# A change to a kernel

A Trainium2 kernel in Tile. Each change is traced through the code before it is run; then its result is given, and at the end why.

## The reference

~~~python
import jax, jax.numpy as jnp
from jax import lax
import numpy as np
D_MODEL = 1024
BATCH = 1
SEQ = 1024
DEPTH = 1
DEC_BATCH = 8
DEC_SEQ = 1
PAST_LEN = 8192
PAGE_SIZE = 128
D_A = D_MODEL
CHUNK = 128
N_GROUPS_A = D_A // CHUNK
GD_A = D_A // N_GROUPS_A
D_B = D_MODEL
POOL_WINDOWS = (2, 4, 8, 16)
N_GROUPS_B = len(POOL_WINDOWS)
GD_B = D_B // N_GROUPS_B
POOL_BUF = max(POOL_WINDOWS) - 1
PLE_DIM = 256
EPS = 1e-6
SPLITS = (D_A, 2 * D_A, 3 * D_A, 3 * D_A + D_B, 3 * D_A + 2 * D_B, 3 * D_A + 2 * D_B + D_MODEL)
D_IN = 3 * D_A + 2 * D_B + 2 * D_MODEL
kernel_name = "gated_chunk_gmlp_pool_hybrid_step"
def _rmsnorm(x, g):
    x32 = x.astype(jnp.float32)
    r = x32 * lax.rsqrt(jnp.mean(x32 * x32, axis=-1, keepdims=True) + EPS)
    return (r * g.astype(jnp.float32)).astype(x.dtype)
def _layernorm(x, g, b):
    x32 = x.astype(jnp.float32)
    mu = jnp.mean(x32, axis=-1, keepdims=True)
    xc = x32 - mu
    r = xc * lax.rsqrt(jnp.mean(xc * xc, axis=-1, keepdims=True) + EPS)
    return (r * g.astype(jnp.float32) + b.astype(jnp.float32)).astype(x.dtype)
def _chunk_spatial_mix(vn, w_s, b_s):
    bn, L, _ = vn.shape
    pad = (-L) % CHUNK
    vp = jnp.pad(vn, ((0, 0), (0, pad), (0, 0)))
    nc = (L + pad) // CHUNK
    vp = vp.reshape(bn, nc, CHUNK, N_GROUPS_A, GD_A)
    w = jnp.tril(w_s)
    s = jnp.einsum('hts,bcshd->bcthd', w, vp) + jnp.transpose(b_s)[None, None, :, :, None]
    return s.reshape(bn, nc * CHUNK, D_A)[:, :L]
def _pool_branch(xb, prev, pos0, w_lin, scale):
    bn, L, _ = xb.shape
    ext = jnp.concatenate([prev, xb], axis=1)
    e32 = ext.astype(jnp.float32)
    cs = jnp.concatenate([jnp.zeros_like(e32[:, :1]), jnp.cumsum(e32, axis=1)], axis=1)
    pos = pos0 + jnp.arange(L, dtype=jnp.int32)
    x32 = xb.astype(jnp.float32)
    outs = []
    for g, w in enumerate(POOL_WINDOWS):
        sl = slice(g * GD_B, (g + 1) * GD_B)
        win_sum = (cs[:, POOL_BUF + 1:POOL_BUF + 1 + L, sl]
                   - cs[:, POOL_BUF + 1 - w:POOL_BUF + 1 - w + L, sl])
        cnt = jnp.minimum(pos + 1, w).astype(jnp.float32)[None, :, None]
        outs.append(win_sum / cnt - x32[..., sl])
    pooled = jnp.stack(outs, axis=2).astype(xb.dtype)
    mixed = jnp.einsum('blgc,gcd->blgd', pooled, w_lin).reshape(bn, L, D_B) * scale
    return mixed, ext[:, -POOL_BUF:]
def _layer(h, p, prev_pool, pos0, pre_g, w_in, ln_g, ln_b, w_s, b_s, w_pool, pool_scale,
           w_pa, w_pb, w_out, post_g, w_ple, w_pg, ple_in_g, ple_out_g):
    L = h.shape[1]
    xn = _rmsnorm(h, pre_g)
    proj = jnp.einsum('bld,de->ble', xn, w_in)
    u, v, z_a, x_b, z_b, g_a, g_b = jnp.split(proj, SPLITS, axis=-1)
    u = jax.nn.gelu(u)
    vn = _layernorm(jax.nn.gelu(v), ln_g, ln_b)
    y_a = u * _chunk_spatial_mix(vn, w_s, b_s) * jax.nn.silu(z_a)
    pooled, new_pool = _pool_branch(x_b, prev_pool, pos0, w_pool, pool_scale)
    y_b = pooled * jax.nn.silu(z_b)
    m = (jax.nn.sigmoid(g_a) * jnp.einsum('ble,ed->bld', y_a, w_pa)
         + jax.nn.sigmoid(g_b) * jnp.einsum('ble,ed->bld', y_b, w_pb))
    h = h + _rmsnorm(jnp.einsum('bld,de->ble', m, w_out), post_g)
    e = jnp.einsum('blp,pd->bld', p, w_ple)
    gate = jax.nn.sigmoid(jnp.einsum('bld,de->ble', _rmsnorm(h, ple_in_g), w_pg))
    h = h + _rmsnorm(gate * e, ple_out_g)
    start = ((L - 1) // CHUNK) * CHUNK
    return h, vn[:, start:], new_pool
def setup_inputs(seed: int = 0) -> dict:
    key = jax.random.key(seed)
    ks = jax.random.split(key, 32)
    f32 = jnp.float32
    nrm = lambda k, shape, s: jax.random.normal(k, shape, f32) * s
    return {
        "x_prompt": nrm(ks[0], (BATCH, SEQ, D_MODEL), 1.0),
        "x_sample": nrm(ks[1], (DEC_BATCH, DEC_SEQ, D_MODEL), 1.0),
        "state_pool": nrm(ks[2], (DEPTH, DEC_BATCH, POOL_BUF, D_B), 1.0),
        "p_prompt": nrm(ks[3], (DEPTH, BATCH, SEQ, PLE_DIM), 1.0),
        "p_sample": nrm(ks[4], (DEPTH, DEC_BATCH, DEC_SEQ, PLE_DIM), 1.0),
        "pre_g": 1.0 + nrm(ks[5], (DEPTH, D_MODEL), 0.02),
        "w_in": nrm(ks[6], (DEPTH, D_MODEL, D_IN), D_MODEL ** -0.5),
        "ln_g": 1.0 + nrm(ks[7], (DEPTH, D_A), 0.02),
        "ln_b": nrm(ks[8], (DEPTH, D_A), 0.02),
        "w_s": nrm(ks[9], (DEPTH, N_GROUPS_A, CHUNK, CHUNK), CHUNK ** -0.5),
        "b_s": 1.0 + nrm(ks[10], (DEPTH, N_GROUPS_A, CHUNK), 0.02),
        "w_pool": nrm(ks[11], (DEPTH, N_GROUPS_B, GD_B, GD_B), GD_B ** -0.5),
        "pool_scale": 1.0 + nrm(ks[12], (DEPTH, D_B), 0.02),
        "w_pa": nrm(ks[13], (DEPTH, D_A, D_MODEL), D_A ** -0.5),
        "w_pb": nrm(ks[14], (DEPTH, D_B, D_MODEL), D_B ** -0.5),
        "w_out": nrm(ks[15], (DEPTH, D_MODEL, D_MODEL), D_MODEL ** -0.5),
        "post_g": 1.0 + nrm(ks[16], (DEPTH, D_MODEL), 0.02),
        "w_ple": nrm(ks[17], (DEPTH, PLE_DIM, D_MODEL), PLE_DIM ** -0.5),
        "w_pg": nrm(ks[18], (DEPTH, D_MODEL, D_MODEL), D_MODEL ** -0.5),
        "ple_in_g": 1.0 + nrm(ks[19], (DEPTH, D_MODEL), 0.02),
        "ple_out_g": 1.0 + nrm(ks[20], (DEPTH, D_MODEL), 0.02),
    }
def reference(x_prompt, x_sample, state_pool, p_prompt, p_sample, pre_g, w_in, ln_g, ln_b,
              w_s, b_s, w_pool, pool_scale, w_pa, w_pb, w_out, post_g, w_ple, w_pg,
              ple_in_g, ple_out_g):
    hp, hs = x_prompt, x_sample
    pv_list, pp_list, sv_list, sp_list = [], [], [], []
    for i in range(DEPTH):
        lw = (pre_g[i], w_in[i], ln_g[i], ln_b[i], w_s[i], b_s[i], w_pool[i], pool_scale[i],
              w_pa[i], w_pb[i], w_out[i], post_g[i], w_ple[i], w_pg[i], ple_in_g[i], ple_out_g[i])
        zero_prev = jnp.zeros((hp.shape[0], POOL_BUF, D_B), hp.dtype)
        hp, pv, pp = _layer(hp, p_prompt[i], zero_prev, 0, *lw)
        hs, sv, sp = _layer(hs, p_sample[i], state_pool[i], PAST_LEN, *lw)
        pv_list.append(pv); pp_list.append(pp); sv_list.append(sv); sp_list.append(sp)
    prompt_chunk_v = jnp.stack(pv_list)
    prompt_pool = jnp.stack(pp_list)
    sample_chunk_v = jnp.stack(sv_list)
    sample_pool = jnp.stack(sp_list)
    return (hp, hs, prompt_chunk_v, prompt_pool, sample_chunk_v, sample_pool)
_drawn_inputs = setup_inputs
def setup_inputs(seed=0):
    import zlib
    import numpy as np
    out = dict(_drawn_inputs(seed))
    spreads = {}
    factors = {'ln_g': 8.01,
     'ln_b': 8.462,
     'b_s': 33.898,
     'pool_scale': 23.579,
     'post_g': 13.128,
     'ple_in_g': 29.597,
     'ple_out_g': 19.795}
    for name, (base, spread) in spreads.items():
        noise = np.random.default_rng([zlib.crc32(name.encode()), seed]).standard_normal(out[name].shape)
        drawn = base * np.exp(spread * noise) if base else spread * noise
        out[name] = __import__('jax').numpy.asarray(drawn.astype(out[name].dtype))
    for name, factor in factors.items():
        out[name] = (out[name] * factor).astype(out[name].dtype)
    return out
~~~

## The kernel

This version passes the check below. Parts that the changes do not touch are left out, as marked.

~~~python
from contextlib import ExitStack
import concourse.bass as bass
import concourse.tile as tile
from concourse import mybir
from concourse._compat import with_exitstack
from concourse.masks import make_identity
F32 = mybir.dt.float32
F32R = mybir.dt.float32r
BF16 = mybir.dt.bfloat16
AF = mybir.ActivationFunctionType
ALU = mybir.AluOpType
P = 128
D = 1024
NB = D // P
SEQ = 1024
NS = 8
T = SEQ + NS
HALF = 512
QUART = 256
WIDE = T - HALF
QT = WIDE // 2
EPS = 1e-6
POOL_BUF = 15
FAST = (1, 1, 0, 1)
SIDES = (0, 1, 0, 0, 0, 1, 0, 0)
EARLY = 40.0
WE = 1
PUSH = {'hs': -4.0, 'norm': -5.0, 'half': 0.0, 'cut': -1.0, 'e': 2.0, 'we': -2.0, 'vw': -9.0, 'p': 3.0, 'out': 3.0, 'sub': 3.0, 'tok': 1.0}
WARM = 9
EDGES = 3
HEAD = 7
SCRIPT = (('r', 0), ('n',), ('r', 1), ('p',), ('y',), ('r', 2), ('r', 3), ('x', 0), ('x', 1), ('b',), ('t',), ('r', 4), ('e', 2, 0), ('r', 5), ('e', 2, 1), ('e', 3, 0), ('m',), ('e', 3, 1), ('s',), ('r', 6))
MERGED = ((0, 'P1'), (1, 'P1'), (0, 'P2'), (1, 'P2'), (2, 'P1'), (2, 'P2'), (0, 'P7'), (0, 'P6'), (1, 'P7'), (1, 'P6'), (0, 'P5'), (0, 'P3'), (1, 'P5'), (1, 'P3'), (2, 'P7'), (2, 'P6'), (0, 'P4'), (1, 'P4'), (2, 'P5'), (2, 'P3'), (2, 'P4'))
LOADS = (('s',), ('w', 1), ('x', 4), ('x', 5), ('x', 6), ('x', 7), ('p',), ('q',))
HASTE = 8.0
TURNS = ((6, 8, 15), (14, 15, 18), (20, 28, 30), (27, 32, 36))
# ... lines 37 to 42 stand in the diff
WINDOWS = (2, 4, 8, 16)
PLE = 256
SLOTS = 46
AHEAD = 3
U0, V0, ZA0, XB0, ZB0, GA0, GB0 = (i * D for i in range(7))
class Op:
    def __init__(self, engine, seq, at, fixed):
        self.engine, self.seq, self.at, self.fixed = engine, seq, at, fixed
        self.calls, self.spent, self.busy, self.moved, self.table = [], [], 0.0, 0.0, 0
        self.before, self.after, self.names, self.fresh = set(), [], set(), set()
        self.late, self.ready, self.waits, self.patience = None, 0.0, 0, Planner.PATIENCE
        self.push = 0.0
class View:
    STEPS = ("rearrange", "bitcast", "unsqueeze", "to_broadcast")
    def __init__(self, name, model, steps=()):
        self.name, self.model, self.steps = name, model, steps
    def __getitem__(self, index):
        return View(self.name, self.model[index], (*self.steps, lambda ap: ap[index]))
    def __getattr__(self, method):
        if method not in View.STEPS:
            return getattr(self.model, method)
        def step(*args, **kwargs):
            return View(self.name, getattr(self.model, method)(*args, **kwargs),
                        (*self.steps, lambda ap: getattr(ap, method)(*args, **kwargs)))
        return step
    @property
    def tensor(self):
        return self
    def on(self, ap):
        for step in self.steps:
            ap = step(ap)
        return ap
class Wide:
    def __init__(self, tiles):
        self.tiles = tiles
    def __getitem__(self, index):
        _, q, *rest = index
        if isinstance(q, int):
            return self.tiles[q][(slice(None), *rest)]
        return Wide([t[(slice(None), *rest)] for t in self.tiles])
    @staticmethod
    def piece(a, q):
        if isinstance(a, Wide):
# ... lines 86 to 92 left out
class Planner:
# ... lines 94 to 118 left out
    def space(self, ap):
        dims, start = list(ap.ap), ap.offset
        if bass.MemoryType.DRAM in str(ap.space):
            row = ap.tensor.shape[-1]
            first, start = divmod(start, row)
            rows = sum(s // row * (n - 1) for s, n in dims if s >= row)
            return (ap.tensor.name, first, first + rows + 1,
                    ((start, start + sum(s * (n - 1) for s, n in dims if s < row) + 1),))
        row, parts = dims[0]
        first, start = divmod(start, row)
# ... lines 129 to 136 left out
        return ap.tensor.name, first, first + parts, tuple(pieces)
# ... lines 138 to 155 left out
    def touch(self, op, ap, writes):
        space, keep = self.space(ap), []
        whole = self.tags.get(space[0]) == "acc"
        for o, s, w in self.seen.get(space[0], ()):
# ... lines 160 to 165 left out
            keep.append((o, s, w))
# ... lines 167 to 184 left out
    def take(self, engine, method, args, kwargs):
# ... lines 186 to 199 left out
        else:
            op = Op(engine, len(self.ops), self.clock, self.fixed)
            op.patience, op.push = self.patience, self.push
            self.ops.append(op)
        self.open = (group, op) if engine == "tensor" else None
        op.calls.append((method, args, kwargs))
        op.spent.append(op.busy)
# ... lines 207 to 225 left out
    def wanted(self):
        for tag, most in self.queues.items():
            live = []
            for name in [n for n in self.users if self.tags.get(n) == tag]:
                first = next(iter(self.users[name]))
                if len(live) == most:
                    over = [(max(o.seq for o in self.users[n]), n) for n in live]
                    old = min(x for x in over if x[0] < first.seq)[1]
# ... lines 234 to 236 left out
                live.append(name)
        for op in self.ops:
            op.waits = len(op.before)
            op.fresh = {n for n in op.names if self.tags.get(n) == "slot"}
            for o in op.before:
                o.after.append(op)
        for op in reversed(self.ops):
            took = op.busy + (op.lands + op.moved / self.RATE if op.moved else self.SEEN.get(op.engine, 0))
            ends = [o.late - took for o in op.after] + ([op.at] if op.engine == "tensor" else [])
            op.late = min(ends, default=min(op.at + 30.0, self.clock + 12.0))
        for op in self.ops:
            op.late -= op.push
    def order(self):
# ... lines 250 to 254 left out
        last = dict.fromkeys(left, ((0, 0), 0.0))
# ... lines 256 to 259 left out
        for o in self.ops:
            if not o.waits:
                ready[o.engine].append(o)
        def soonest(o):
            t = max(free[o.engine], o.ready)
            if not o.fixed:
                lead = self.LOAD if o.moved and o.fresh else self.LEAD
                t = max(t, min(o.late - lead, o.at) + slip)
# ... lines 268 to 275 left out
        def rank(o):
# ... lines 277 to 280 left out
            return min(o.late, o.at + o.patience) + (3.0 if o.table and o.table != table else 0)
        while done < len(self.ops):
            best = None
            for e in self.ENGINES:
# ... lines 285 to 288 left out
                if could:
                    now = min(t for t, _ in could)
                    o = min((o for t, o in could if t <= now + 1e-9), key=lambda o: (rank(o), o.seq))
                    soon = [(t, u) for t, u in could if now < t < now + o.busy and u.late + slip <= t
                            and t + u.busy + self.SPARED < o.late + slip]
# ... lines 294 to 302 left out
            if fixed[e]:
                fixed[e].pop()
            could = [r for r in row if r[0] <= now + 1e-9]
            for name in sorted(o.fresh):
                r = could.pop(0 if o.fixed else -1)
# ... lines 308 to 316 left out
            if o.moved:
                pipe = max(pipe, end) + o.moved / (self.RATE if end > 26 else 0.41)
                end = pipe + o.lands
                rings[e].append(end)
# ... lines 321 to 324 left out
            for spent, call in zip(o.spent, o.calls):
                key = (0, o.seq) if o.fixed else (1, now + spent)
                calls.append((key, done, e, call))
            for a in o.after:
                a.ready = max(a.ready, end if o.moved or a.engine == e else end + self.SEEN[e])
                a.waits -= 1
                if not a.waits:
                    ready[a.engine].append(a)
            for name in o.names:
                if name in left:
                    left[name] -= 1
                    last[name] = max(last[name][0], key), max(last[name][1], end)
                    if not left[name]:
                        row.append((max(last[name][1] + 0.3, key[1] if key[0] else 0.0), self.place[name]))
# ... lines 339 to 355 left out
):
# ... lines 357 to 361 left out
    accp = ctx.enter_context(tc.tile_pool(name="accp", bufs=1, space=bass.MemoryType.PSUM))
    bankp = ctx.enter_context(tc.tile_pool(name="bankp", bufs=2, space=bass.MemoryType.PSUM))
    plan = Planner(nc, SLOTS, {"bank": 2})
# ... lines 365 to 382 left out
    def banks(i):
        return one if i == 2 else [acc[i][:, q] for q in range(2)]
    def bank(name):
        n_name[0] += 1
        return plan.tile(bankp.tile([P, 512], F32, tag="bank", name=f"{name}_{n_name[0]}"), "bank")
    acc = [Wide([plan.tile(accp.tile([P, 512], F32, tag=f"acc{i}{q}", name=f"acc{i}{q}"), "acc") for q in range(2)])
           for i in range(2)]
    one = [plan.tile(accp.tile([P, 512], F32, tag=f"one{i}", name=f"one{i}"), "acc") for i in range(2)]
    for i, w in enumerate(acc):
# ... lines 392 to 422 left out
    def gather(parts, part, n=P):
# ... lines 424 to 428 left out
        parts.append(part)
# ... lines 430 to 444 left out
    def quarter(kp, j):
        both = big[:, 2 * kp : 2 * kp + 2, :].rearrange("p a t -> p (a t)")
        return (both[:, 2 * HALF :] if j else both[:, : 2 * HALF]).rearrange("p (k t) -> p k t", k=2)
# ... lines 448 to 478 left out
    class Stored(Operand):
# ... lines 480 to 484 left out
        def load(self, what):
            key, i, j = self.ROWS[what]
            first = self.wide if key == "low" else HALF
            c = slice(first, first + self.wide) if j else slice(0, first)
# ... lines 489 to 497 left out
        def cut(self, what):
            for kk in range(2):
                split(self.raw.pop((what, kk)), *self.new(what, kk))
# ... lines 501 to 508 left out
    class Weights:
# ... lines 510 to 513 left out
        def fetch(self, *halves):
            for i in halves or range(2):
                if self.roomy:
                    self.mine[i] = rooms.pop(0)
# ... lines 518 to 521 left out
        def leave(self, i):
            if i in self.mine:
                rooms.append(self.mine.pop(i))
# ... lines 525 to 551 left out
    class Features:
        new = staticmethod(lambda wide: turn("wide", acc) if wide else turn("one", one))
# ... lines 554 to 565 left out
        bank = staticmethod(lambda ps, q: ps[:, q])
        @staticmethod
        def places():
            n = turn("pair", (0, 1))
            return one[n], one[1 - n], acc[0], acc[1]
    class Tokens:
# ... lines 572 to 577 left out
        bank = staticmethod(lambda ps, q: ps)
        places = staticmethod(lambda: (acc[1][:, 0], one[1], one[0], acc[0][:, 0]))
    class Halves(Tokens):
# ... lines 581 to 583 left out
        bank = staticmethod(lambda ps, q: ps[:, q])
        pieces = staticmethod(lambda ps, wide: [(ps[:, q, :QUART], c) for q, c in enumerate(Halves.cut)])
        places = staticmethod(lambda: (acc[1][:, 0], one[1], Wide([a.tiles[1] for a in acc]), acc[0][:, 0]))
# ... lines 587 to 598 left out
    def product(form, ps, weights, operand, what, first, last, again=False):
        plan.apart()
        wide = what not in ("B11", "B21", "T4")
        (wh, wl), early = weights, plan.clock < EARLY
        terms = [(k, i) for k in range(4) for i in range(3)]
        if early:
# ... lines 605 to 609 left out
        for m, (n, q) in enumerate(order):
            if (early and n in (4, 6, 10) and not q) or (again and len(pieces) > 1 and m == 3):
# ... lines 612 to 614 left out
            w, x = ((wh, xh), (wl, xh), (wh, xl))[i] if early else ((wh, xh), (wh, xl), (wl, xh))[i]
            o, c = pieces[q]
            nc.tensor.matmul(o, w[:, k, :], x[:, c], start=first and n == 0, stop=last and n == 11,
# ... lines 618 to 625 left out
    def strassen(weights, operand, user, form=Features, order=None):
        steps, at = [], {}
        plan = (("P1", "A11", "B11", "r1"), ("P6", "S2", "T2", "r2"), ("P2", "A12", "B21", "r1"),
                ("P7", "S3", "T3", "r3"), ("P4", "A22", "T4", "r5"), ("P5", "S1", "T1", "r4"),
                ("P3", "S4", "B22", "r4"))
        place = {p: r for p, _, _, r in plan}
        def evacuate(p):
            ps = form.view(at[place[p]], p not in ("P1", "P2", "P4"))
            if p == "P1":
                both = slot("u", form.sums)
                at["u"], at["u7"] = both[:, 0], both[:, 1]
# ... lines 637 to 658 left out
            elif p == "P4":
# ... lines 660 to 662 left out
        for p, a, b, r in sorted(plan, key=lambda x: order.index(x[0])) if order else plan:
# ... lines 664 to 668 left out
            steps.append(Step(lambda a=a: weights.prepare(a), run, lambda p=p: evacuate(p)))
        steps[0].loads = lambda: (weights.fetch(), user.loads())
        steps[-1].after.append(user.finish)
        return steps
    def seeded(weights, operand, user, form=Features, last=False):
        steps, at, cut, like = [], {}, form.cut, form.like
        plan_of = (("P1", "A11", "B11"), ("P7", "S3", "T3"), ("P6", "S2", "T2"), ("P2", "A12", "B21"),
                   ("P5", "S1", "T1"), ("P4", "A22", "T4"), ("P3", "S4", "B22"))
        part = lambda ps, q, c: form.bank(ps, q)[:, : c.stop - c.start]
        def evacuate(p):
# ... lines 679 to 682 left out
            elif p == "P7":
                at["w"] = slot("w", (P, form.sums[2]))
                w = at["w"] if last else like(at["w"])
                nc.scalar.activation(out=w, in_=seven if last else form.view(seven, True), func=AF.Copy)
# ... lines 687 to 694 left out
            elif p == "P4":
                user.direct(1, 0, four)
            elif not last:
                user.direct(0, 1, form.view(two, True))
        for p, a, b in plan_of:
            def run(p=p, a=a, b=b):
# ... lines 701 to 704 left out
                r = {"P1": "r1", "P2": "r1", "P4": "r4", "P7": "r3"}.get(p, "r2")
                new = p in ("P1", "P7")
                if last and p == "P3":
# ... lines 708 to 711 left out
                product(Tokens if r in ("r1", "r4") or (last and r == "r3") else form, at[r], weights.ready[a], operand, b,
                        new, True, not new)
            steps.append(Step(lambda a=a: weights.prepare(a), run, lambda p=p: pushed("out" if form.tail else "tok", evacuate, p)))
# ... lines 715 to 719 left out
        steps[-1].after.append(user.finish)
        return steps
    class Second:
# ... lines 723 to 726 left out
        def raw(self, kk, j):
            first = quarter(kk, 0)
            if not j:
                return [first[:, :, :QT]]
            return [first[:, :, QT:HALF], brim[:, kk]]
# ... lines 732 to 735 left out
        def prepare(self):
# ... lines 737 to 744 left out
            for kk in range(2):
                hi, lo = self.parts[kk] = [slot(f"second{c}", (P, 2, WIDE), F32R) for c in "hl"]
# ... lines 747 to 753 left out
    def duet(a, b, second, last, there=None):
        sides, ats, w, banked = (a, b), ({}, {}), {}, {}
        plan_of = (("P1", "A11", "B11", "r1"), ("P6", "S2", "T2", "r2"), ("P2", "A12", "B21", "r1"),
                   ("P5", "S1", "T1", "r2"), ("P4", "A22", "T4", "r4"), ("P3", "S4", "B22", "r2"))
# ... lines 758 to 763 left out
        def evacuate(n, p):
# ... lines 765 to 776 left out
            elif p == "P4":
# ... lines 778 to 790 left out
        def weights():
            raw = slot("third", (P, 8, P)) if there is None else there.rearrange("p (k m) -> p k m", m=P)
# ... lines 793 to 808 left out
            for i, key in enumerate(("S4", "S2", "S1", "S3")):
                w[key] = [t[:, 2 * i : 2 * i + 2] for t in (hi, lo)]
        small = {"P1": ("A11", "B11", 0), "P7": ("S3", "T3", 2), "P6": ("S2", "T2", 1), "P2": ("A12", "B21", 0),
                 "P5": ("S1", "T1", 1), "P4": ("A22", "T4", 0), "P3": ("S4", "B22", 1)}
        def sub_run(p):
            key, what, r = small[p]
            new = p in ("P1", "P7")
            if new:
                banked[r] = bank("q")[:, :QT] if r else acc[1][:, 0, :QT]
                banked[1] = acc[1][:, 1, :QT]
            plan.apart()
            wh, wl = w[key]
            terms = [(k, a, x) for k in range(2) for xh, xl in [second.at(what, k)]
                     for a, x in ((wh, xh), (wh, xl), (wl, xh))]
            for n, (k, a, x) in enumerate(terms):
                nc.tensor.matmul(banked[r], a[:, k], x, start=new and n == 0, stop=n == 5, skip_group_check=not new)
        def sub_out(p):
            left, right = slice(0, QT), slice(QT, WIDE)
            seven = kept(1)[:, left]
            copy = lambda out, r: nc.scalar.activation(out=out, in_=banked[r], func=AF.Copy)
            if p == "P1":
                copy(banked[1], 0)
            elif p == "P7":
                copy(seven, 2)
            elif p == "P2":
                copy(kept(0)[:, left], 0)
                add(banked[0], banked[1], seven)
            elif p == "P5":
                add(kept(1)[:, right], banked[1], seven)
            elif p == "P4":
                copy(seven, 0)
            elif p == "P3":
                copy(kept(0)[:, right], 1)
        def group(ps, prepare=nothing):
            def run():
                for do in (sub_run, lambda p: pushed("sub", sub_out, p)):
                    for p in ps:
                        do(p)
            return Step(prepare, run, nothing)
        x, y = list(main(0)), list(main(1))
        early = [group(("P1", "P7"), weights), group(("P6", "P2")), group(("P5",))]
        early[0].loads, early[0].room = lambda: [side[0].fetch(0) for side in sides], 2
        x[0].loads, x[0].room = lambda: (a[0].fetch(1), a[1].loads()), 1
# ... lines 852 to 858 stand in the diff
        def __init__(self, pair, key="o"):
            self.pair, self.key, self.out = pair, key, None
            self.todo = []
        def loads(self):
            pass
        def outs(self):
            if self.out is None:
                self.out = [slot(self.key) for _ in range(2)]
            return self.out
        def direct(self, m, j, ps):
            nc.scalar.activation(out=halves(self.outs()[m], j), in_=ps, func=self.func)
        def summed(self, m, j, ps, u, free=None):
            add(halves(self.outs()[m], j), ps, u)
            self.todo.append((m, j))
        def spans(self):
            todo, self.todo = self.todo, []
            for m in range(2):
                js = sorted(j for mm, j in todo if mm == m)
                if js:
                    yield self.out[m], slice(HALF if js[0] else 0, T if js[-1] else HALF), m
        def finish(self):
            if self.func != AF.Copy:
                for t, c, _ in self.spans():
                    nc.scalar.activation(out=t[:, c], in_=t[:, c], func=self.func)
            self.done()
        def done(self):
            pass
    def run_stream(steps, first):
        for s in range(first, len(steps)):
            step = steps[s]
            for f in step.before:
                f()
            def load():
                while fetched[0] < min(len(steps), s + FETCH + 1):
                    step = steps[fetched[0]]
                    if step.room > len(rooms):
                        return
                    if step.loads:
                        step.loads()
                    fetched[0] += 1
            load()
            for t in range(prepared[0], min(len(steps), s + AHEAD + 1)):
# ... lines 901 to 911 left out
    class Moving:
# ... lines 913 to 920 left out
        def cut(self, n, kks=None):
            for kk in range(self.nk // 2) if kks is None else kks:
                hi = slot(f"{self.name}hi", (P, 2, HALF), F32R)
                lo = slot(f"{self.name}lo", (P, 2, HALF), F32R)
                split(self.raw.pop((n, kk)), hi, lo)
# ... lines 926 to 952 left out
    def sample_turned(src, nk, gain=None):
        st = slot("sst", (P, nk, NS))
        ps = bank("psst").rearrange("p (k t) -> p k t", t=16)
# ... lines 956 to 963 left out
    def sample_steps(key, src, steps, turned, finish):
        rows, ps = {}, []
# ... lines 966 to 969 left out
        def run(r):
            if not ps:
                ps.append(bank("sps"))
# ... lines 973 to 982 left out
    def norm_scale(t):
        xt, n = (xe, NS) if t == S else (xts[t], P)
        nc.vector.tensor_scalar_mul(xt[:n], xt[:n], roots.pop(t)[:n])
# ... lines 986 to 995 left out
    def x_half(j, kps):
        for kp in kps:
            ps = [bank("pst") for _ in range(2)] if kp == 1 else banks(PST[kp])
# ... lines 999 to 1011 left out
    def x_extra():
        ps = bank("pxe").rearrange("p (k t) -> p k t", k=NB)
# ... lines 1014 to 1025 left out
    NPAIR = NB // 2
    vsums = cpool.tile([P, NPAIR], F32, tag="vsums", name="vsums")
# ... lines 1028 to 1030 left out
    def v_sample(out, pair):
        ps = bank("vt")
# ... lines 1033 to 1049 left out
    def ln_stats(t, n=P):
# ... lines 1051 to 1054 left out
        else:
            nc.vector.transpose(out=v, in_=blocks[t])
            nc.scalar.activation(out=blocks.pop(t), in_=v, func=AF.Copy, accum_out=total)
# ... lines 1058 to 1063 left out
    def ln_apply(t, n=P):
        v = vtok(t)
        nm, r = lnv.pop(t)
# ... lines 1067 to 1088 left out
    def spatial_weights():
        ws = lnt["ws"]
        nc.gpsimd.affine_select(out=ws, in_=ws, pattern=[[0, NB], [-1, P]], compare_op=ALU.is_ge,
                                fill=0.0, base=0, channel_multiplier=1)
        lnt["wst"] = []
        for h4 in range(0, NB, 4):
            w = slot("wst", (P, 4, 2, P), F32R)
            ps = bank("psw")
# ... lines 1097 to 1099 left out
            lnt["wst"].append(w)
        ps = bank("lncol")
        nc.tensor.transpose(ps[:, : 2 * NB], lnt["vec"][: 2 * NB, :], ident[: 2 * NB, : 2 * NB])
        nc.vector.tensor_copy(lncol, ps[:, : 2 * NB].rearrange("p (i k) -> p i k", i=2))
    def spatial_offsets():
# ... lines 1105 to 1107 left out
        for h4, w in zip(range(0, NB, 4), lnt["wst"]):
            ps = bank("rowsum")
# ... lines 1110 to 1119 left out
    def spatial(t):
        vh, vl = lnv.pop(("cut", t))
        for h2 in range(0, NB, 2):
            ps = bank("mix").rearrange("p (h c t) -> p h c t", h=2, c=2)
# ... lines 1124 to 1135 left out
    def sample_spatial():
        ps = bank("smix").rearrange("p (h t) -> p h t", h=NB)
# ... lines 1138 to 1140 left out
        first = lnt["bs"].rearrange("p (h t) -> p h t", h=NB)[:, :, :1]
        add(smix_s, smix_s, first.to_broadcast([P, NB, NS]))
    kept = {}
    for key in ("ga", "gb", "ya", "yb"):
# ... lines 1145 to 1155 left out
    def reload(key, b, name=None, there=None):
        t = slot(name) if there is None else there
# ... lines 1158 to 1181 left out
    class ZA(User):
        func = AF.Silu
        def done(self):
            u = us.pop(self.pair)
# ... lines 1186 to 1196 left out
        def store(self):
            for m, z in enumerate(self.out):
                spill("ya", 2 * self.pair + m, z)
            if self.pair >= 2:
                self.others = [reload("ya", 2 * (self.pair - 2) + m, there=flat[:, KEPT + m * T : KEPT + (m + 1) * T])
# ... lines 1202 to 1208 left out
    def small_tables():
        for g, w in enumerate(WINDOWS):
            m = masks[g] = small.tile([P, NS], F32, tag="mask", name=f"mask{g}", bufs=NPAIR)
            nc.gpsimd.memset(m, 1.0)
            nc.gpsimd.affine_select(out=m, in_=m, pattern=[[-POOL_BUF, NS]], compare_op=ALU.is_ge,
                                    fill=0.0, base=w - 1 - POOL_BUF, channel_multiplier=1)
            nc.gpsimd.affine_select(out=m, in_=m, pattern=[[POOL_BUF, NS]], compare_op=ALU.is_ge,
                                    fill=0.0, base=POOL_BUF - 1, channel_multiplier=-1)
    state_sb = tail = flat[:, KEPT + 2 * T : KEPT + 2 * T + D]
    past = cpool.tile([P, NB, NS], F32, tag="past", name="past")
    def state_sums():
        n = NS * POOL_BUF
        ps = bank("state").rearrange("p (b t) -> p b t", b=NB)
        for b in range(NB):
            nc.tensor.matmul(ps[:, b, :NS], state_sb[:n, b * P : (b + 1) * P], masks[b // 2][:n, :],
                             start=True, stop=True)
        nc.vector.tensor_copy(past, ps[:, :, :NS])
    class XB(User):
        def tails(self):
            ps = bank("tail")
            b = 2 * self.pair
            for i in range(2):
                nc.tensor.transpose(ps[:, i * P : (i + 1) * P], self.out[i][:, T - P : T], ident)
            nc.scalar.activation(out=tail[96:P, b * P : (b + 2) * P], in_=ps[96:P, : 2 * P], func=AF.Copy)
            if b == NB - 2:
                dma(o_pool[0, 0], tail[P - NS - POOL_BUF : P - NS, :])
                dma(o_spool[0, :, POOL_BUF - 1, :], tail[P - NS : P, :])
        def window(self, i):
            b = 2 * self.pair + i
            w = WINDOWS[self.pair]
            levels = w.bit_length() - 1
            x = self.out[i]
            s, free = x, [flat[:, KEPT + n * T : KEPT + (n + 1) * T] for n in range(2)]
            for lev in range(levels):
                d = 1 << lev
                o = free.pop(0)
                add(o[:, d:SEQ], s[:, d:SEQ], s[:, : SEQ - d])
                nc.gpsimd.tensor_copy(out=o[:, :d], in_=s[:, :d])
                if s is not x:
                    free.append(s)
                s = o
            add(s[:, SEQ:T], past[:, b, :], x[:, SEQ:T])
            fix = small.tile([P, POOL_BUF], F32, tag="fix", name=f"fix{b}", bufs=2)
            mul(fix[:, : w - 1], s[:, : w - 1], rc[:, : w - 1])
            nc.vector.scalar_tensor_tensor(out=s, in0=s, scalar=1.0 / w, in1=x,
                                           op0=ALU.mult, op1=ALU.subtract)
            sub(s[:, : w - 1], fix[:, : w - 1], x[:, : w - 1])
            q_h[b], q_l[b] = slot("qh", dt=F32R), slot("ql", dt=F32R)
            split(s, q_h[b], q_l[b])
    class ZB(User):
# ... lines 1259 to 1265 stand in the diff
            dma(held["raw"], w_pool[g].rearrange("(k p) m -> p k m", p=P))
        def prepare():
            w = slot("wpoolw", (P, 2, 2, 2 * P), F32R)
            split(held["raw"], w[:, 0], w[:, 1])
            held["w"] = w
        for m in range(2):
# ... lines 1272 to 1278 stand in the diff
                        for i, (w, x) in enumerate(((0, hi), (0, lo), (1, hi))):
                            for o, cols in Features.pieces(ps, j == 1):
                                nc.tensor.matmul(o, held["w"][:, w, k, c],
                                                 x[:, j * HALF + cols.start : j * HALF + cols.stop],
                                                 start=k == 0 and i == 0, stop=k == 1 and i == 2)
            def evacuate(m=m):
                z = zbs[g][m]
                for j in range(2):
                    nc.vector.scalar_tensor_tensor(out=halves(z, j), in0=Features.view(held[m, j], j == 1),
                                                   scalar=col(1, 2 * g + m), in1=halves(z, j),
                                                   op0=ALU.mult, op1=ALU.mult)
            steps.append(Step(nothing if m else prepare, run, evacuate))
        steps[0].loads = loads
        return steps
    class Merge(User):
        def loads(self):
            self.out = [reload(self.key, 2 * self.pair + m, self.key) for m in range(2)]
        def row(self, m, j):
            return halves(big[:, 2 * self.pair + m, :], j)
        def direct(self, m, j, ps):
            mul(self.row(m, j), ps, halves(self.out[m], j))
        def summed(self, m, j, ps, u, free=None):
            free = ps if free is None else free
            add(free, ps, u)
            self.direct(m, j, free)
    class MergeB(Merge):
        def direct(self, m, j, ps):
            o, row = halves(self.out[m], j), self.row(m, j)
            mul(o, ps, o)
            add(row, row, o)
    def pairs_of(c0, cls, key):
        return [(Weights(inp(c0, i), key, c0 != V0), cls(i, key)) for i in range(NPAIR)]
    def at(step, f):
        step.after.append(f)
    EDGE = ("P1", "P2", "P7", "P6", "P5", "P3", "P4")
    vsteps, vusers = [], []
    for i, (w, u) in enumerate(pairs_of(V0, V, "v")):
        vsteps.append(strassen(w, xop, u, order=EDGE) if i < EDGES else seeded(w, xop, u))
        vusers.append(u)
    second, starts, duos = Second(xop), [], []
    def lists(pairs, duets, there=None, last=False):
        done, rest = [], list(enumerate(pairs))
# ... lines 1321 to 1346 stand in the diff
    merged = lambda src, i: src[:, 2 * i * P : (2 * i + 2) * P]
    pausers = [Merge(i, "ga") for i in range(NPAIR)]
    pasteps = [seeded(Weights(merged(w_pa, i), "pa"), yaop, u)
               for i, u in enumerate(pausers)]
    pbusers = [MergeB(i, "gb") for i in range(NPAIR)]
    pbsteps = [seeded(Weights(merged(w_pb, i), "pb"), ybop, u)
               for i, u in enumerate(pbusers)]
    every = lambda groups: [s for g in groups for p in g for s in p]
    steps = [vsteps[i][EDGE.index(p)] for i, p in MERGED]
# ... lines 1356 to 1363 stand in the diff
        before = [*vsteps, *gasteps, *[p for u in usteps for p in u], *[p for b in bsteps for p in b[:2]], *gbsteps]
        lasts = next(before[i - 1] for i, p in enumerate(before) if p[0] is first)
        places = (1, 3, 5) if any(lasts is p for p in duos) else (3, 4, 5)
        for step, e in zip([lasts[i] for i in places], early):
            steps.insert(steps.index(step) + 1, e)
    at(vsteps[0][0], ln_loads)
    at(vsteps[1][4], spatial_weights)
    at(steps[steps.index(vsteps[3][0]) - FETCH + 6], second.keep)
    at(gasteps[-1][SECOND], second.prepare)
    for i, u in enumerate(vusers):
        at(steps[steps.index(vsteps[i][-1]) + 3], lambda u=u, i=i: v_sample(u.out, i))
    at(vsteps[3][0], ln_rows)
    flow = [s for p in gasteps for s in p] + [s for p in usteps[0] for s in p]
    for n, t in enumerate([NB - 1, *range(NB - 1)]):
        s = PACE[0] + PACE[1] * n
        at(flow[s - 2], lambda t=t: v_fetch(t))
        at(flow[s], lambda t=t: ln_stats(t))
        at(flow[s], lambda t=t: ln_apply(t))
        at(flow[s + 1], lambda t=t: v_split(t))
        at(flow[s + 5], lambda t=t: spatial(t))
    at(flow[4], lambda: ln_stats(S, NS))
    at(flow[5], lambda: ln_apply(S, NS))
    at(flow[6], sample_spatial)
    at(flow[8], spatial_offsets)
    uflow = every(usteps) + bsteps[0][0] + bsteps[0][1]
    for i, z in enumerate(zausers):
        at(uflow[14 * (i + 1) + 2], z.store)
    at(bsteps[0][0][2], pool_state)
    at(bsteps[0][0][4], state_sums)
    for g, u in enumerate(xusers):
        at(bsteps[g][1][4], u.tails)
        for i in range(2):
            at(bsteps[g][1][1 + 2 * i], lambda u=u, i=i: u.window(i))
        def store(g=g):
            for m in range(2):
                spill("yb", 2 * g + m, zbs[g][m])
            if g >= 2:
# ... lines 1401 to 1407 stand in the diff
        for m in range(2):
            at(uflow[14 * (i + 1) + 4 + 3 * m], lambda i=i, m=m: zausers[i].sums(m))
    PARTS = ("B11", "T3", "T2", "B21", "T1", "T4", "B22")
    def turn_over(op, loads, cuts, parts=PARTS):
        for what, l, c in zip(parts, loads, cuts):
            at(l, lambda what=what: op.load(what))
            at(c, lambda what=what: op.cut(what))
    p, l, c = gbsteps[2], gbsteps[3], pasteps[0]
    turn_over(yaop, l, [*l[1:], c[0]])
    p, l, c = pasteps[2], pasteps[3], pbsteps[0]
    turn_over(ybop, l, [*l[1:], c[0]])
    rows = lambda t: NS if t == S else P
    x_of = lambda t: x_sample if t == S else x_prompt[t * P : (t + 1) * P, :]
    y_of = lambda t: y_sample if t == S else y_prompt[t * P : (t + 1) * P, :]
    gains = {}
    def column_sums(key, src, b):
        if key == "wo":
            lo, hi = raw = [flat[:, KEPT + i * D : KEPT + (i + 1) * D] for i in range(2)]
        else:
            lo, hi = raw = [slot(f"{key}raw", (P, D)) for _ in range(2)]
        for i, t in enumerate(raw):
            k = 4 * i + b
            if key == "wo":
                dma(t, src[k * P : (k + 1) * P, :])
            else:
                for q in range(4):
                    dma(t[32 * q : 32 * q + 32, :], src[(8 * q + k) * 32 : (8 * q + k + 1) * 32, :])
                nc.scalar.activation(out=t, in_=t, func=AF.Copy, scale=col(2, k))
                spill("wg", k, t)
        return lambda: store_sums(key, b, lo, hi, HALF)
    def column_steps(key, src, steps):
        for b, (l, c) in enumerate(steps):
            held = []
            at(l, lambda b=b, held=held: held.append(column_sums(key, src, b)))
            at(c, lambda held=held: held[0]())
    column_steps("wo", w_out, [(uflow[WO[0] + WO[1] * i], uflow[WO[0] + 3 + WO[1] * i]) for i in range(4)])
    column_steps("wg", w_pg, [(p[0], p[3]) for p in (usteps[2][0], bsteps[1][0], bsteps[2][0], bsteps[3][0])])
    half = lambda j: slice(j * HALF, (j + 1) * HALF)
    h_of, parts, hn_of, samples = {}, {}, {}, {}
    def start(t, name):
        h_of[t], parts[t] = slot(name, (P, D)), []
    class Out(User):
# ... lines 1450 to 1460 left out
        def summed(self, m, j, ps, u, free=None):
# ... lines 1462 to 1467 left out
    def out_finish(t):
        r = rows(t)
        h = h_of[t][:r]
        rs = rstd(parts.pop(t), r)
# ... lines 1472 to 1475 left out
    def gate_norm(t):
        r = rows(t)
        h = h_of.pop(t)
# ... lines 1479 to 1487 left out
        scales[t] = rstd(parts.pop(t), P, hscales[:, t : t + 1])
    def gate_input(t):
        if t == S:
            samples["h"] = sample_turned(hn_of.pop(t), NB)
# ... lines 1492 to 1520 left out
    def gate_finish(t):
        r = rows(t)
        rs = rstd(parts.pop(t), r)
        g = ge.pop(t)
# ... lines 1525 to 1541 left out
        def direct(self, m, j, ps, c=None):
# ... lines 1543 to 1545 left out
        def summed(self, m, j, ps, u, free=None):
# ... lines 1547 to 1562 left out
    outsteps = [seeded(Turned(i, "m"), woop, Out(i), Tokens) for i in range(NPAIR)]
    embeds = [Embed(i) for i in range(NPAIR)]
    gatesteps = [seeded(Turned(i, "h"), wgop, embeds[i], Halves if i == NPAIR - 1 else Tokens, i == NPAIR - 1) for i in range(NPAIR)]
# ... lines 1566 to 1585 left out
    for i in range(NPAIR):
# ... lines 1587 to 1591 left out
    def p_load(h):
        praw.append(slot("p", (P, 4, PLE)))
# ... lines 1594 to 1599 left out
    def p_turn(h):
        hi, lo = pcut[h] = slot("ph", (P, 2, HALF), F32R), slot("pl", (P, 2, HALF), F32R)
        for q in range(2):
            ps = bank("pp").rearrange("p (k t) -> p k t", k=2)
# ... lines 1604 to 1619 left out
        ps = banks(e_ps[q, n])
# ... lines 1621 to 1629 left out
    def embed_out(q, n, fast=False):
        e = slot("e", (P, 2, HALF))
        ps = e_ps.pop((q, n))
        for o, i in [(e, acc[ps])] if ps < 2 else [(e[:, i], one[i]) for i in range(2)]:
# ... lines 1634 to 1640 left out
    def embed_sample():
        e, ps, turned = slot("es", (P, D)), bank("sps"), sample_turned(praw[2], 2)
# ... lines 1643 to 1645 left out
    def begin():
        psl = slot("psamp", (P, PLE))
        praw.append(slot("p", (P, 4, PLE)))
# ... lines 1649 to 1656 left out
        for i, v in enumerate((pre_g, pool_scale, ple_in_g)):
            there, k = vecs[i * NB : (i + 1) * NB, :], v[0].rearrange("(k p) -> k p", p=P)
            if i == 2:
                there = there.rearrange("k (q f) -> k q f", q=4)
                k = v[0].rearrange("(q k f) -> k q f", q=4, k=NB)
            dma(there, k)
# ... lines 1663 to 1665 left out
        for what, *rest in LOADS:
            get[what](*rest)
        praw.append(psl)
        loaded = [rest[0] for what, *rest in LOADS if what == "w"]
# ... lines 1670 to 1675 left out
        ps = bank("warm")
# ... lines 1677 to 1688 left out
        vps = bank("vecs")
# ... lines 1690 to 1722 left out
        for what, *rest in SCRIPT:
            if what != "r":
                do[what](*rest)
                continue
            for s in range(prepared[0], rest[0] + 1 + AHEAD):
                steps[s].prepare()
            prepared[0] = rest[0] + 1 + AHEAD
            steps[rest[0]].run()
            steps[rest[0]].evacuate()
# ... lines 1732 to 1747 left out
def kernel(**inputs):
# ... lines 1749 to 1755 left out
    for name in _INS:
        a = _np.ascontiguousarray(inputs[name])
        arrays[f"in_{name}_dram"] = a
        args.append(nc.dram_tensor(f"in_{name}_dram", a.shape, _mybir.dt.from_np(a.dtype), kind="ExternalInput").ap())
    for i, (shape, dtype) in enumerate(_OUTS):
        dt = _mybir.dt.from_np(_np.dtype(dtype))
        args.append(nc.dram_tensor(f"out_{i}_dram", shape, dt, kind="ExternalOutput").ap())
# ... lines 1763 to 1766 left out
~~~

## The check

Each version is built for the chip and then run in the instruction-level simulator with its race detector on. The run must end, and the outputs must be finite and agree with the reference within bounds. A version can fail by a data race, a semaphore race, a deadlock, NaN or inf, wrong values, a read of memory that it has not written, or a refusal by the build. The simulator fills memory that was never written with NaN and refuses most reads of bytes that still belong to an earlier tile. Tile gives a tile its slot at its first write; tiles of one tag take their slots in the order in which the code first writes them, while other ready work may be reordered; a deadlock over slots is found when the kernel is built.

## Change 1, to the kernel above

~~~diff
--- before.py
+++ after.py
@@ -37,6 +37,7 @@
 OS, GS = 6, 12
 THIRD = (2, 3)
 SECOND = 0
+MIX = 4
 WO = (17, 6)
 PACE = (5, 3)
 PST = (0, None, 2, 1)
@@ -852,7 +853,7 @@
         y[0].loads, y[0].room = lambda: (b[0].fetch(1), b[1].loads()), 1
         x[-1].after.append(a[1].finish)
         y[-1].after.append(b[1].finish)
-        fill = (("P3",), ("P4",)) if last else (("P4", "P3"), ())
+        fill = (("P3",), ("P4",)) if last == 1 else (("P4", "P3"), ())
         return early, [x[0], group(fill[0]), *x[1:]], [y[0], group(fill[1]), *y[1:]]
     class User:
         func = AF.Copy
@@ -1259,7 +1260,7 @@
         func = AF.Silu
         def done(self):
             zbs[self.pair] = self.out
-    def mixes(g, lone=False):
+    def mixes(g):
         steps, held = [], {}
         def loads():
             held["raw"] = slot("wpool", (P, 2, 2 * P))
@@ -1272,7 +1273,7 @@
             def run(m=m):
                 for j in range(2):
                     plan.apart()
-                    ps = held[m, j] = acc[0 if lone else 1 - m] if j else bank("accm")
+                    ps = held[m, j] = acc[1] if j else bank("accm")
                     c = slice(m * P, (m + 1) * P)
                     for k in range(2):
                         hi, lo = q_h[2 * g + k], q_l[2 * g + k]
@@ -1321,26 +1322,27 @@
         while rest:
             i, first = rest.pop(0)
             if i in duets:
-                early, *both = duet(first, rest.pop(0)[1], second, last and not rest, there)
+                early, *both = duet(first, rest.pop(0)[1], second, last if not rest else 0, there)
                 starts.append((early, both[0][0]))
                 done += both
                 duos.append(both[1])
             else:
                 done.append(seeded(first[0], xop, first[1]))
         return done
-    DGA, DU, DX, DGB = (), (0, 1, 2, 3), (), ()
+    DGA, DU, DX, DGB = (), (0, 1, 2, 3), (0, 1, 2, 3), ()
     third = flat[:, KEPT + 2 * T + D : KEPT + 2 * T + 2 * D]
     gasteps = lists(pairs_of(GA0, Gate, "ga"), DGA)
     usteps, zausers = [], []
     for i, (u, z) in enumerate(zip(pairs_of(U0, U, "u"), pairs_of(ZA0, ZA, "za"))):
-        usteps.append(lists((u, z), (0,) if i in DU else (), third if i in THIRD else None, i == max(DU, default=0) and 0 not in DX))
+        usteps.append(lists((u, z), (0,) if i in DU else (), third if i in THIRD else None, (i + 1 if i < NPAIR - 1 else 0) not in (DU if i < NPAIR - 1 else DX)))
         zausers.append(z[1])
     bsteps, xusers = [], []
     for g, (x, z) in enumerate(zip(pairs_of(XB0, XB, "xb"), pairs_of(ZB0, ZB, "zb"))):
-        bsteps.append((*lists((x, z), (0,) if g in DX else (), third), mixes(g, (g + 1 in DX if g < NPAIR - 1 else 0 in DGB))))
+        bsteps.append((*lists((x, z), (0,) if g in DX else (), third,
+                              2 if g == NPAIR - 1 else g + 1 not in DX), mixes(g)))
         xusers.append(x[1])
     gb = pairs_of(GB0, Gate, "gb")
-    gbsteps = lists(gb[:2], DGB, third, True) + lists(gb[2:], ())
+    gbsteps = lists(gb, DGB, third, True)
     c = [T + 4 * w for w in (0, HALF, HALF + WIDE, HALF + 2 * WIDE)]
     through = {what: flat[:, c[i] : c[i + 1]] for i, what in enumerate(("T4", "T1", "B22"))}
     yaop, ybop = stored("ya", kept["ya"], WIDE, through), stored("yb", kept["yb"], WIDE)
@@ -1356,8 +1358,9 @@
     steps += [s for p in vsteps[EDGES:] + gasteps for s in p] + every(usteps)
     late = []
     for g, (x, z, mix) in enumerate([*bsteps, (*gbsteps[:2], [])]):
-        ends = (g if g < NPAIR else 4) in ((*DX, 4) if 0 in DGB else DX)
-        steps += x + late[: 1 if ends else 2] + z + late[1 if ends else 2 :]
+        alone = g == NPAIR - 1 and g in DX and 0 not in DGB
+        steps += x[:MIX] + late[:1] + (x[MIX:] + z[:1] + late[1:] + z[1:] if alone else
+                                       x[MIX : MIX + 1] + late[1:] + x[MIX + 1 :] + z)
         late = mix
     steps += [s for p in gbsteps[2:] + pasteps + pbsteps for s in p]
     for early, first in starts:
@@ -1401,7 +1404,7 @@
                 yblow[g] = [reload("yb", 2 * (g - 2) + m, "yblow") for m in range(2)]
         at(bsteps[g][2][1], store)
         if g >= 2:
-            then = (bsteps[g + 1][1] if g + 1 not in DX else gbsteps[0]) if g + 1 < NPAIR else gbsteps[1]
+            then = bsteps[g + 1][1] if g + 1 < NPAIR else gbsteps[1]
             for m in range(2):
                 at(then[1 + 3 * m], lambda g=g, m=m: store_sums("yb", 2 * (g - 2) + m, yblow[g][m], zbs[g][m]))
     for i in (2, 3):
~~~

### Trace

1. The diff in its order.
- `MIX = 4` is a new split index.
- `fill` now tests `last == 1`, which affects the sub-products on `acc[1]`.
- `mixes` drops `lone`. The j=1 accumulator is always `acc[1]`; j=0 stays on `bank("accm")`.
- `lists` passes `last if not rest else 0`.
- `DX` becomes (0, 1, 2, 3), so XB/ZB pairs become duets using `third`.
- The `last` argument of `usteps` is recomputed.
- `bsteps` gets 2 or a boolean as `last`.
- `gbsteps` becomes one `lists` call.
- The mix steps move inside `x` of the next group, or after `z[:1]` for the last one.
- `then` is simplified.

2. Values of `last`. For `usteps`, i=0..2 tests `i+1 not in DU`, which is False. i=3 tests `0 not in DX`, also False. `bsteps` g=0..2 gives False, and g=3 gives 2. All compare unequal to 1, so every duet has fill `("P4", "P3"), ()`. Before, u pair 3 had True and split P3/P4. It is now followed by another duet, so this is the form that pairs 0..2 already had.

3. Does the fill finish the sub-product in time? The early groups run P1+P7, P6+P2, then P5. `kept(1)[:, right]` is written at P5, `kept(0)[:, left]` at P2, `kept(1)[:, left]` at P4 by `copy(seven, 0)`, and `kept(0)[:, right]` at P3. P4 before P3 is harmless: P4 accumulates on `banked[0]`, P3 on `banked[1]`. In P5, `add(kept(1)[:, right], banked[1], seven)` reads `seven` before P4 overwrites it. All four quarters are complete at x[1].

4. Where do the early groups land? `before` contains `b[:2]` of each group. For `bsteps[0]` the preceding list is `usteps[3][1]`, a member of `duos` by identity, so places are (1, 3, 5). The same holds for bsteps 1..3 in the previous group's second list. `acc[1]` is therefore live from after y[1] of group g-1 until x[1] of group g. Between x[1] and y[1] of group g it carries no sub state.

5. Does a mix fall in a live stretch? At g=1, `x[:4]` is x0, the group, x1, x2; then mix 0 m=0, `x[4]`, mix 0 m=1, `x[5:]`, and `z`. Both mixes come after the fill at index 1 and before z[1], after which the early of group 2 starts. The mix writes `acc[1]` with `start=k == 0 and i == 0`, and `evacuate` reads both halves. Mix m=1 reuses `acc[1]` after that read, an edge that `touch` records for tag "acc". Group 2 is the same. Had `last == 1` stayed in force, P4's `banked[0]` would have been live across the mix; `last == 1` with values 0 and 2 excludes that.

6. Does the main part of a duet use `acc[1]` there? The lines binding `ats` are left out. In a duet with `last` 0, the next duet's sub state occupies `acc[1]` during y[2..6], and its own during x[0]. The four-pair U sequence already ran the nonlast form with main products across those stretches. Thus the nonlast form leaves `acc[1]` alone for both sides at x[0] and in y.

7. Group 3, `last` = 2. `alone` is true: g is 3, 3 is in `DX`, and 0 is not in `DGB`. The order is x0..x3, mix 2 m=0, x4..x6, z0, mix 2 m=1, z1..z6. m=1 comes after z[0] and before z[1], which is the empty group, so it is clear if the second side does not hold its wide r2 in `acc[1]`. Which banks x1..x6 use under a truthy `last` is in omitted lines. In the earlier code u pair 3 had truthy `last` and P4 of the sub-product stayed in `acc[1][:, 0]` until y[1], across all of x. So x in that form could not use `acc[1]`, and m=0 after x3 is safe.

8. Mixes of group 3 enter `gbsteps[0]`, a seeded list. Its places are `one[n], one[1 - n], acc[0], acc[1]`. Narrow products r1 and r4 fit the single banks, leaving r2 and r3 wide. P7 (r3) is evacuated to `w` at step 1. r2 accumulates P6, P5, P3 throughout. If r3 is `acc[1]`, mixes after steps 3 and 4 meet it dead. If r2 were `acc[1]`, values would break. The unpacking is omitted; the natural order (r1, r4, r2, r3) fits the return, as does the choice of `acc[1]`. This remains a residual risk.

9. `bank` tag: at most two are live. The `banked[2]` bank is written by P7 and copied in the same group. `accm` is read in its own evacuate. The tails, state and transposes run in after hooks. No third holder is forced.

10. `yblow` timing. For g=2, `store` hangs on mix 2 m=1, which is between z[0] and z[1] of group 3. Its users are at `bsteps[3][1][1]` and `[4]`, so the key exists. For g=3, `store` is in `gbsteps[0]`, and use is at `gbsteps[1][1]` and `[4]`. Both are ordered.

11. `q_h`, `q_l`, `zbs`. `window` runs at z[1] and z[3] of group g; the fill gives `kept` before `a[1].finish` on x[-1], so `self.out` is complete. `zbs[g]` is set on the last z step. Mix g comes in the next group. `past` is written at `bsteps[0][0][4]`, before z[1]. Lists keep seven entries: six main steps and one group, so the `uflow` indices still hold.

12. `third` spans `KEPT + 2T + D` to `+ 2D`; `tail` stops at `KEPT + 2T + D`, and `window` stays below `KEPT + 2T`. These are disjoint. The U pairs 2 and 3 already used `third`, and the planner orders rewrites. `second.at` is built from `xop` pieces prepared in the last gate pair; its four or so slots now live through `bsteps[2][1]` and x[1] of group 3. The kept copy is in `brim`.

13. Slot pressure. Extra live slots in the B phase include the second parts and `kept`, beside q pairs (8 across adjacent groups at worst), z outputs, `wpool`, `wpoolw` and `yblow`. Within each group the mixes come before z[1], which bounds the q pairs. The total of 46 cannot be formed from the printed lines. `gbsteps` as one call is identical, because `DGB` is empty.

14. Forecast. No printed line gives a fault. The riskiest access is the mix writing `acc[1]` inside a duet's first list, closed by `last == 1` being false, so P4 and P3 both drain at x[1], and by the early groups not starting until after y[1]. The residual risks are slot exhaustion and the unseen unpacking of `places`. The version is expected to pass.

Verdict before the run: it passes the check (chance of passing: 77 in 100).

### Result

The version passed the check. It also gave the right result on a Trainium2 chip.

## Why change 1 passed

A near version gave wrong values:

~~~text
output 0 (1, 1024, 1024): relative error 4.003e-01 (under 2e-2 is asked for); farthest at (0, 681, 455): 11.731438636779785 for -112.09447479248047
output 1 (8, 1, 1024): relative error 2.255e-06 (under 2e-2 is asked for); farthest at (3, 0, 656): -53.0832405090332 for -53.08456039428711
output 2 (1, 1, 128, 1024): relative error 9.625e-07 (under 2e-2 is asked for); farthest at (0, 0, 23, 187): 53.427730560302734 for 53.42760467529297
output 3 (1, 1, 15, 1024): relative error 8.280e-07 (under 2e-2 is asked for); farthest at (0, 0, 1, 843): -2.9868323802948 for -2.9868271350860596
[cut]
~~~

From that version to this one:

~~~diff
--- before.py
+++ after.py
@@ -854,5 +854,5 @@
         x[-1].after.append(a[1].finish)
         y[-1].after.append(b[1].finish)
-        fill = (("P3",), ("P4",)) if last else (("P4", "P3"), ())
+        fill = (("P3",), ("P4",)) if last == 1 else (("P4", "P3"), ())
         return early, [x[0], group(fill[0]), *x[1:]], [y[0], group(fill[1]), *y[1:]]
     class User:
@@ -1323,5 +1323,5 @@
             i, first = rest.pop(0)
             if i in duets:
-                early, *both = duet(first, rest.pop(0)[1], second, last and not rest, there)
+                early, *both = duet(first, rest.pop(0)[1], second, last if not rest else 0, there)
                 starts.append((early, both[0][0]))
                 done += both
@@ -1340,5 +1340,5 @@
     for g, (x, z) in enumerate(zip(pairs_of(XB0, XB, "xb"), pairs_of(ZB0, ZB, "zb"))):
         bsteps.append((*lists((x, z), (0,) if g in DX else (), third,
-                              (g + 1 if g < NPAIR - 1 else 0) not in (DX if g < NPAIR - 1 else DGB)), mixes(g)))
+                              2 if g == NPAIR - 1 else g + 1 not in DX), mixes(g)))
         xusers.append(x[1])
     gb = pairs_of(GB0, Gate, "gb")
@@ -1359,5 +1359,7 @@
     late = []
     for g, (x, z, mix) in enumerate([*bsteps, (*gbsteps[:2], [])]):
-        steps += x[:MIX] + late[:1] + x[MIX : MIX + 1] + late[1:] + x[MIX + 1 :] + z
+        alone = g == NPAIR - 1 and g in DX and 0 not in DGB
+        steps += x[:MIX] + late[:1] + (x[MIX:] + z[:1] + late[1:] + z[1:] if alone else
+                                       x[MIX : MIX + 1] + late[1:] + x[MIX + 1 :] + z)
         late = mix
     steps += [s for p in gbsteps[2:] + pasteps + pbsteps for s in p]
~~~

The place most easily broken is `acc[1]` in group 3. The duet keeps its sub-product in `banked[0]` = `acc[1][:, 0, :QT]`. The P2 evacuation seeds it with `add(banked[0], banked[1], seven)`, and P4 must then accumulate on it. The mixes of group 2 run inside group 3's two lists and also write `acc[1]`, with `start=k == 0 and i == 0`. By the code, P4 must be issued before any mix.

In the near version `0 not in DGB` made `last` True for g=3, so `if last` put P4 at z[1], after both mixes, which stood just before x[4] and x[5]. P4 then added to what the mixes left there, and `copy(seven, 0)` stored it. This is an ordered overwrite, so it gives wrong values and no race.

The message fits. `kept(1)[:, left]` covers QT = 260 columns, in the second half tokens 512 to 771, and the farthest error is at token 681. The sample columns lie in `right`, and output 1 is good at 2.255e-06.

Now g=3 passes 2 and `last == 1` is false, so P4 and P3 run at x[1], before the first mix. The change in `lists` is needed too: `2 and not rest` is True, and True equals 1. The same diff also moves the second mix of group 2 from before x[5] to after z[0]. That move does not cure this fault, since P4 at z[1] would still come after both mixes, and the printed lines do not show whether it is needed for another reason.

The trace in hindsight. The forecast was right. Step 5 decided it: it names `banked[0]` as live across the mix if `last == 1` held, which is what the near version ran into. Steps 2, 3 and 7 supply the values 0 and 2, the drain at x[1] and the order in group 3. Steps 6 and 7 infer the main products' banks from lines left out; step 8 guesses the unpacking of `places`; step 13 forms no slot total. The pass settles those doubts: the build found slots for everything, and the values agreed in the simulator and on the chip.

To carry over. When steps are interleaved into a list whose PSUM accumulator is seeded early and finished late, place the seed, the last accumulating product and every foreign `start` write to that bank in issue order, and evaluate any flag that moves the last product, including what `and not` does to an integer.
